# A change to a kernel

A Trainium2 kernel in Tile. Each change is traced through the code before it is run; then its result is given, and at the end why.

## The inputs

From the reference program:

~~~python
D_MODEL = 2048
BATCH = 1
SEQ = 512
DEPTH = 1
N_META = 16
BLOCK = 128
N_PAD = BLOCK - N_META
WINDOW = 128
ATT_HEADS = 16
ATT_KV_HEADS = 4
ATT_GROUP = ATT_HEADS // ATT_KV_HEADS
ATT_HEAD_DIM = D_MODEL // 32
ATT_WIDTH = ATT_HEADS * ATT_HEAD_DIM
ATT_KV_WIDTH = ATT_KV_HEADS * ATT_HEAD_DIM
ML_HEADS = 4
ML_V_DIM = D_MODEL // 8
ML_QK_DIM = ML_V_DIM // 2
ML_WIDTH = ML_HEADS * ML_V_DIM
ML_QK_WIDTH = ML_HEADS * ML_QK_DIM
CONV_WIDTH = 4
GATE_SOFTCAP = 15.0
IN_SIZES = (ATT_WIDTH, ATT_KV_WIDTH, ATT_KV_WIDTH,
            ML_QK_WIDTH, ML_QK_WIDTH, ML_WIDTH,
            ML_WIDTH, ML_HEADS, ML_HEADS)
IN_COLS = sum(IN_SIZES)
MIX_WIDTH = ATT_WIDTH + ML_WIDTH
D_FF = 4 * D_MODEL
N_BUCKETS = 32
MAX_DISTANCE = 128
EPS = 1e-6
NEG = -1e30
kernel_name = "hymba_swa_sink_mlstm_sqrelu"
_drawn_inputs = setup_inputs
def setup_inputs(seed: int = 0) -> dict:
    key = jax.random.key(seed)
    ks = jax.random.split(key, 16)
    f32 = jnp.float32
    nrm = lambda k, shape, s: jax.random.normal(k, shape, f32) * s
    return {
        "x": nrm(ks[0], (BATCH, SEQ, D_MODEL), 1.0),
        "meta_tokens": nrm(ks[1], (N_META, D_MODEL), 1.0),
        "w_in": nrm(ks[2], (DEPTH, D_MODEL, IN_COLS), D_MODEL ** -0.5),
        "conv_w": nrm(ks[3], (DEPTH, CONV_WIDTH, 2 * ML_QK_WIDTH), CONV_WIDTH ** -0.5),
        "conv_b": nrm(ks[4], (DEPTH, 2 * ML_QK_WIDTH), 0.01),
        "b_igate": nrm(ks[5], (DEPTH, ML_HEADS), 0.1),
        "b_fgate": jnp.linspace(3.0, 6.0, ML_HEADS, dtype=f32)[None] + nrm(ks[6], (DEPTH, ML_HEADS), 0.1),
        "attn_sinks": nrm(ks[7], (DEPTH, ATT_HEADS), 0.5),
        "rel_bias": nrm(ks[8], (N_BUCKETS, ATT_HEADS), 0.5),
        "mh_norm": 1.0 + nrm(ks[9], (DEPTH, ML_WIDTH), 0.02),
        "w_out": nrm(ks[10], (DEPTH, MIX_WIDTH, D_MODEL), MIX_WIDTH ** -0.5),
        "norm_mix": 1.0 + nrm(ks[11], (DEPTH, D_MODEL), 0.02),
        "norm_mlp": 1.0 + nrm(ks[12], (DEPTH, D_MODEL), 0.02),
        "w_up": nrm(ks[13], (DEPTH, D_MODEL, D_FF), D_MODEL ** -0.5),
        "w_down": nrm(ks[14], (DEPTH, D_FF, D_MODEL), D_FF ** -0.5),
        "norm_final": 1.0 + nrm(ks[15], (D_MODEL,), 0.02),
    }
def setup_inputs(seed=0):
    import zlib
    import numpy as np
    out = dict(_drawn_inputs(seed))
    spreads = {}
    factors = {'conv_b': 64.0,
     'b_igate': 25.133,
     'attn_sinks': 185.72,
     'mh_norm': 64.652,
     'norm_mix': 4.198,
     'norm_mlp': 10.885,
     'norm_final': 20.753}
    for name, (base, spread) in spreads.items():
        noise = np.random.default_rng([zlib.crc32(name.encode()), seed]).standard_normal(out[name].shape)
        drawn = base * np.exp(spread * noise) if base else spread * noise
        out[name] = __import__('jax').numpy.asarray(drawn.astype(out[name].dtype))
    for name, factor in factors.items():
        out[name] = (out[name] * factor).astype(out[name].dtype)
    return out
~~~

## The kernel

This version passes the check below. Parts that the changes do not touch are left out, as marked.

~~~python
import math
from contextlib import ExitStack
import numpy as np
import concourse.bass as bass
import concourse.tile as tile
from concourse import mybir
from concourse._compat import with_exitstack
F32 = mybir.dt.float32
F32R = mybir.dt.float32r
AF = mybir.ActivationFunctionType
ALU = mybir.AluOpType
PSUM = bass.MemoryType.PSUM
DRAM = bass.MemoryType.DRAM
P = 128
D = 2048
KT = D // P
SEQ = 512
NB = SEQ // P
META = 16
TOK = META + SEQ
HALF = TOK // 2
HEADS = 16
KV = 4
GRP = 4
HD = 64
MH = 4
MV = 256
FF = 8192
NBUCKET = 32
MAXDIST = 128
EPS = 1e-6
NEG = -1e30
NA0 = 4
WARM = 5
QB = 2
NQ = FF // P // 2
HTOK = SEQ // 2
NS_ = 3
FB = 6
MAN = {mybir.EngineType.PE}
ORDER = (0, 1, 5, 4, 6, 2, 3)
VL = 384
VM = 144
Q0, K0, V0, MQ0, MK0, MV0, MO0, G0 = 0, 1024, 1280, 1536, 2048, 2560, 3584, 4608
C_GMIX, C_GMLP, C_MH, C_CW, C_CB, C_SINK, C_GB, C_II = 0, 16, 32, 40, 72, 80, 96, 104
C_ID, C_TRI, C_MASK, C_ONE = 112, 240, 368, 496
C_N = 624
def q_columns():
    cols = []
    for ct in range(8):
        p, g = divmod(ct, GRP)
        for half in range(2):
            h = (2 * p + half) * GRP + g
            cols += list(range(h * HD, (h + 1) * HD))
    return np.array(cols)
# ... lines 56 to 71 left out
def hybrid_layer(ctx, tc, io, out):
    nc = tc.nc
    pe, act, dve, pool, sync = nc.tensor, nc.scalar, nc.vector, nc.gpsimd, nc.sync
    cpool = ctx.enter_context(tc.tile_pool(name="cpool", bufs=1))
    wpool = ctx.enter_context(tc.tile_pool(name="wpool", bufs=3))
    xpool = ctx.enter_context(tc.tile_pool(name="xpool", bufs=1))
    psum = ExitStack()
    gps = psum.enter_context(tc.tile_pool(name="gps", bufs=4, space=PSUM, reuse_waits="tile"))
    aps = psum.enter_context(tc.tile_pool(name="aps", bufs=4, space=PSUM, reuse_waits="tile"))
    dpool = ctx.enter_context(tc.tile_pool(name="dpool", bufs=1, space=DRAM))
    def bank(shape=(P, 512)):
        return gps.tile(list(shape), F32, tag="g", name="g")
    def abank(shape=(P, 512)):
        return aps.tile(list(shape), F32, tag="a", name="a")
    def xslot(i, shape):
        return xpool.tile(list(shape), F32R, tag=f"s{i}", name=f"s{i}")
    cst = cpool.tile([P, C_N], F32, name="cst")
# ... lines 89 to 96 left out
    mhalf = cpool.tile([P, 8], F32, name="mhalf")
    pool.memset(mhalf[:], -0.5)
    def split(dst_hi, dst_lo, src):
        act.copy(dst_hi, src)
        dve.tensor_tensor(out=dst_lo, in0=src, in1=dst_hi.bitcast(F32), op=ALU.subtract)
    def raw_tile():
        return wpool.tile([P, 2048], F32, tag="raw", name="raw", bufs=2)
    def hi_lo():
        hi = wpool.tile([P, 1024], F32R, tag="whi", name="whi")
        lo = wpool.tile([P, 1024], F32R, tag="wlo", name="wlo")
        return hi, lo
    def units(src):
        raw = raw_tile()
        sync.dma_start(out=raw[:], in_=src)
        for u in range(2):
            hi, lo = hi_lo()
            split(hi[:], lo[:], raw[:, u * 1024 : (u + 1) * 1024])
            yield hi, lo
    def rsqrt_mean(ssq, n, name, width, eps=None):
        v = cpool.tile([P, width], F32, name=name)
        if eps is None:
            pool.tensor_scalar(out=v[:], in0=ssq, scalar1=1.0 / n, scalar2=EPS, op0=ALU.mult, op1=ALU.add)
        else:
            pool.tensor_scalar(out=v[:], in0=ssq, scalar1=1.0 / n, scalar2=None, op0=ALU.mult)
            pool.tensor_tensor(out=v[:], in0=v[:], in1=eps, op=ALU.add)
        pool.tensor_tensor(out=v[:], in0=v[:], in1=mhalf[:, :width], op=ALU.pow)
        return v
    b1 = ExitStack()
    bpool = b1.enter_context(tc.tile_pool(name="bpool", bufs=1))
    qa = [bpool.tile([P, GRP, SEQ], F32, name=f"qa{p}") for p in range(2)]
    mq = bpool.tile([P, MH, SEQ], F32, name="mq")
    mk = bpool.tile([P, MH, TOK], F32, name="mk")
    rbc = bpool.tile([P, TOK], F32, name="rbc")
# ... lines 130 to 133 left out
        for u, (hi, lo) in enumerate(units(io["w1"][next(wtile)])):
# ... lines 135 to 144 left out
    def gemm_real():
        ps = bank()
        for u, (hi, lo) in enumerate(units(io["w1"][next(wtile)])):
            for j in range(8):
                kt = 8 * u + j
                wh, wl = hi[:, j * P : (j + 1) * P], lo[:, j * P : (j + 1) * P]
                xhr, xlr = xh[kt][:, META:], xl[kt][:, META:]
                pe.matmul(ps[:], wh, xhr, start=kt == 0, stop=False)
                pe.matmul(ps[:], wh, xlr, start=False, stop=False)
                pe.matmul(ps[:], wl, xhr, start=False, stop=kt == KT - 1)
        return ps
    groups = [(0, 1), (1, 1)] + [(k, 2) for k in range(2, KT, 2)]
    with tc.tile_pool(name="a0", bufs=1) as a0:
        ps0 = [bank() for _ in range(NA0)]
        warm = a0.tile([P, 256], F32, name="warm", tag="dg")
        dve.memset(warm[:], 0.0)
        act.copy(mhalf[:, :1], mhalf[:, 1:2])
        for _ in range(WARM):
            pe.matmul(ps0[0][:, :256], warm[:, :P], warm[:], start=True, stop=True)
        ssq = cpool.tile([P, NB + 1], F32, name="ssq")
        pool.memset(ssq[:], 1.0)
        def square_sums(b):
            n = P if b < NB else META
            xt = a0.tile([P, D], F32, name="xtok", bufs=2)
            sync.dma_start(out=xt[:n], in_=io["x"][b * P : (b + 1) * P] if b < NB else io["meta"])
            act.activation(xt[:n], xt[:n], AF.Square, accum_out=ssq[:n, b : b + 1])
        for k0, kn in groups:
            xr = a0.tile([P, kn, TOK], F32, name=f"xr{k0}")
# ... lines 173 to 203 left out
        dg = a0.tile([P, NB + 1, P], F32, name="dg", tag="dg")
# ... lines 205 to 213 left out
        rb = a0.tile([P, HEADS], F32, name="rb")
# ... lines 215 to 217 left out
        oh = a0.tile([P, VL + VM], F32, name="oh")
        sync.dma_start(out=oh[:], in_=io["oh"])
        vec = a0.tile([HEADS, VL + VM], F32, name="vec")
# ... lines 221 to 224 left out
        vdram = dpool.tile([HEADS, VL + VM], F32, name="vdram")
        sync.dma_start(out=vdram[:], in_=vec[:])
    def evac_q(ps, ct):
        p, g = divmod(ct, GRP)
        dve.scalar_tensor_tensor(
            out=qa[p][:, g], in0=ps[:], scalar=HD**-0.5, in1=rbc[:, META:], op0=ALU.mult, op1=ALU.mult
        )
    for ct in range(NA0):
        evac_q(ps0[ct], ct)
    def scale_rows(dst, ps):
        for s in range(2):
            sl = slice(s * HALF, (s + 1) * HALF)
            dve.tensor_tensor(out=dst[:, sl], in0=ps[s][:], in1=rbc[:, sl], op=ALU.mult)
    attn = ExitStack()
    apool = attn.enter_context(tc.tile_pool(name="apool", bufs=1, reuse_waits="tile"))
    vtok = apool.tile([P, NB, KV * HD], F32, name="vtok")
    vm = apool.tile([P, GRP, P], F32, name="vm")
    kz = {}
    def k_tile(p, ps):
        ks = apool.tile([P, TOK], F32, name="ks", tag="kv_t", bufs=1)
        scale_rows(ks, ps)
        for half in range(2):
            own, other = slice(half * HD, half * HD + HD), slice((1 - half) * HD, (1 - half) * HD + HD)
            zh, zl = (apool.tile([P, 832], F32R, name=f"kz{half}{i}") for i in range(2))
# ... lines 249 to 259 left out
    def v_tile(p):
        ps = gemm_wide()
        vs = apool.tile([P, TOK], F32, name="vs", tag="kv_t", bufs=1)
        vx = apool.tile([P, GRP, P], F32, name="vx", tag="pt", bufs=4)
# ... lines 264 to 278 left out
    def load_bias(p):
        b0 = apool.tile([P, 2 * GRP, 144], F32, name="b0")
        bb = apool.tile([P, 2 * GRP, 272], F32, name="bb")
        h0 = 2 * p * GRP
        W = VL + VM
        base = vdram[:]
        def win(off, pstep, n):
            return bass.AP(
                tensor=base.tensor, offset=base.offset + h0 * W + off,
                ap=[[pstep, P], [W, 2 * GRP], [1, n]],
            )
# ... lines 290 to 294 left out
    def attend(p, n):
# ... lines 296 to 299 left out
        pm = apool.tile([P, 2, GRP, META], F32, name="pm")
        m0 = 0 if n == 0 else 2 * P
        for half in range(2):
            kv = 2 * p + half
            pr = apool.tile([P, GRP, width], F32, name="pr", tag="pr", bufs=2)
            st = apool.tile([P, 5, GRP], F32, name="st", tag="st", bufs=4)
            mx, mn, es, den, rec = (st[:, i] for i in range(5))
            own, other = slice(half * HD, half * HD + HD), slice((1 - half) * HD, (1 - half) * HD + HD)
            qs = apool.tile([P, GRP, P], F32R, name="qs", tag="qs", bufs=QB)
# ... lines 309 to 341 left out
        for half in range(2):
# ... lines 343 to 345 left out
            own_t = apool.tile([P, GRP, P], F32, name="pt", tag="pt", bufs=4)
# ... lines 347 to 349 left out
            else:
                prev_t = apool.tile([P, GRP, P], F32, name="pt", tag="pt", bufs=4)
# ... lines 352 to 355 left out
                pts.append((own_t, prev_t))
        def keys(i, first, last):
            for half in range(2):
                c = (2 * p + half) * HD
                pe.matmul(
                    o[half * HD : half * HD + HD], vtok[:, n - i, c : c + HD],
                    pts[half][i][:].rearrange("p a b -> p (a b)"), start=first, stop=last,
                )
        def meta_keys(last):
            t = abank((P, P))
            pe.transpose(t[:], pm[:].rearrange("p a b c -> p (a b c)"), ident)
            pt = apool.tile([P, P], F32, name="pt", tag="pt", bufs=4)
            act.copy(pt[:], t[:])
            for g in range(GRP):
                pe.matmul(
                    o[:, g * P : (g + 1) * P], vm[:, g], pt[:], start=False, stop=last and g == GRP - 1
                )
# ... lines 373 to 377 left out
    def conv_tile(c):
        ps = gemm_wide()
        r = bpool.tile([P, TOK + 3], F32, name="cr", tag="cr", bufs=2)
        y = bpool.tile([P, TOK], F32, name="cy", tag="cy", bufs=1)
# ... lines 382 to 403 left out
    NS = NB + 1
    gt = {}
    def gate_tile():
        gr = bpool.tile([P, KT * 8], F32, name="gr")
        gw = bpool.tile([P, KT, 16], F32R, name="gw")
# ... lines 409 to 420 left out
        g16 = bpool.tile([16, TOK], F32, name="g16", tag="cy", bufs=1)
# ... lines 422 to 429 left out
        G = bpool.tile([P, NS, 8], F32, name="G")
# ... lines 431 to 438 left out
        def small(name):
            return bpool.tile([P, NS, MH], F32, name=name)
        li, lf, t1, t2, z, z2, acc = (small(f"gt{i}") for i in range(7))
# ... lines 442 to 462 left out
        cs = abank((P, 2, NS * MH))
        pe.matmul(cs[:, 0], tri, lf[:], start=True, stop=True)
        pe.matmul(cs[:, 1], ones, lf[:], start=True, stop=True)
        b_, cb, wc, eb = (bpool.tile([P, NS * MH], F32, name=n) for n in ("gb_", "gcb", "gwc", "geb"))
# ... lines 467 to 473 left out
    def open_mlstm(mpool):
        ml["pool"] = mpool
        ml["v"] = mpool.tile([P, NB, MH, MV + 1], F32, name="mv1")
        ml["vm"] = mpool.tile([META, MH, MV + 1], F32, name="mvm")
        ml["C"] = mpool.tile([P, MH, MV + 1], F32, name="C")
        dve.memset(ml["v"][:, :, :, MV:], 1.0)
        dve.memset(ml["vm"][:, :, MV:], 1.0)
    def mv_tile(c):
        h, half = divmod(c, 2)
        ps = gemm_wide()
        vs = ml["pool"].tile([P, TOK], F32, name="mvs", bufs=1)
        scale_rows(vs, ps)
        t = abank((P, NB, P))
        for b in range(NB):
            pe.transpose(t[:, b], vs[:, META + b * P : META + (b + 1) * P], ident)
        act.copy(ml["v"][:, :, h, half * P : (half + 1) * P], t[:])
        t = abank((META, P))
        pe.transpose(t[:], vs[:, :META], ident)
        act.copy(ml["vm"][:, h, half * P : (half + 1) * P], t[:])
    def state_update(s):
# ... lines 494 to 498 left out
        kw = ml["pool"].tile([P, MH, P], F32, name="kw", bufs=1)
        v = ml["vm"] if s == 0 else ml["v"][:, s - 1]
        C = ml["C"]
# ... lines 502 to 514 left out
    def mlstm_block(n):
        mp = ml["pool"]
        s = n + 1
        tok = slice(n * P, (n + 1) * P)
        ktok = slice(META + n * P, META + (n + 1) * P)
        db = mp.tile([P, MH, P], F32, name="db", bufs=1)
# ... lines 521 to 527 left out
        e = mp.tile([P, MH, P], F32, name="e", bufs=1)
        qs = mp.tile([P, MH, P], F32, name="qs", bufs=1)
# ... lines 530 to 541 left out
        num = mp.tile([P, MH, MV + 1], F32, name="num", bufs=1)
        st = mp.tile([P, 3, MH], F32, name="mst", bufs=2)
        junk = mp.tile([P, MV], F32, name="mjunk", bufs=1)
# ... lines 545 to 576 left out
    def hm_raw(c):
        h, half = divmod(c, 2)
        return mk[:, h, META:] if half else mq[:, h]
    def mo_evac(c, ps):
        g = ml["pool"].tile([P, SEQ], F32, name=f"mo{c}")
        dve.tensor_tensor(out=g[:], in0=ps[:], in1=rbc[:, META:], op=ALU.mult)
        act.activation(g[:], g[:], AF.Sigmoid)
        return g
# ... lines 585 to 601 left out
    open_mlstm(mls.enter_context(tc.tile_pool(name="mpool", bufs=1, reuse_waits="tile")))
# ... lines 603 to 624 left out
    NJ = 4
    KQ = KT // 2
    hd = [[dpool.tile([P, 2, 512], F32, name=f"hd{j}_{i}") for i in range(2)] for j in range(NJ)]
    NC = 8
    fdram = [[dpool.tile([P, 4, 2, HTOK], F32, name=f"fd{i}_{n}") for n in range(2)] for i in range(NQ // 2)]
    ssh = cpool.tile([P, NB, NJ], F32, name="ssh")
    def square_sum(junk, b, j, src):
        act.activation(junk, src, AF.Square, accum_out=ssh[:, b, j : j + 1])
    def tok_gemm(ps, stat, hi, lo, kts, first, last):
        for j, kt in enumerate(kts):
            wh, wl = hi[:, j * 512 : (j + 1) * 512], lo[:, j * 512 : (j + 1) * 512]
            for b in range(NB):
                a, c = stat(kt, b)
                pe.matmul(ps[b][:], a, wh, start=kt == first, stop=False)
                pe.matmul(ps[b][:], a, wl, start=False, stop=False)
                pe.matmul(ps[b][:], c, wh, start=False, stop=kt == last)
    def mix_stat(kt, b):
        t = slice(b * P, (b + 1) * P)
        return ah[kt][:, t], al[kt][:, t]
    b2s = ExitStack()
    b2 = b2s.enter_context(tc.tile_pool(name="b2", bufs=1, reuse_waits="tile"))
    yh, yl = {}, {}
    for p in ORDER:
        for j in range(2):
            yh[p, j] = b2.tile([P, 2, HTOK], F32R, name=f"yh{p}_{j}")
            yl[p, j] = b2.tile([P, 2, HTOK], F32R, name=f"yl{p}_{j}")
    def sum_tile():
        return b2.tile([P, 1024], F32, name="s", tag="s", bufs=NS_)
    def operand(src):
        w = hi_lo()
        split(w[0][:], w[1][:], src)
        return w
    def w_sum(dst, in0, in1, op):
        dve.tensor_tensor(out=dst[:], in0=in0, in1=in1, op=op)
    def up_quad(quad):
        raws = []
        for i in range(2):
            if quad % 2:
                raw = b2b.tile([P, 2048], F32, name=f"raw{i}")
# ... lines 664 to 669 left out
        s1, s2, s3, s4 = (sum_tile() for _ in range(4))
        nb = abank if quad % 2 else bank
        def product(p, w, out, q0=0, q1=KQ, start=True):
            for q in range(q0, q1):
                wh, wl = (t[:, q * P : (q + 1) * P] for t in w)
                ah_, al_ = yh[p, q // 2][:, q % 2], yl[p, q // 2][:, q % 2]
                pe.matmul(out, wh, ah_, start=start and q == 0, stop=False, skip_group_check=True)
                pe.matmul(out, wh, al_, start=False, stop=False, skip_group_check=True)
                pe.matmul(out, wl, ah_, start=False, stop=q == KQ - 1, skip_group_check=True)
        if quad == 0:
# ... lines 680 to 699 left out
            d = b2b.tile([P, 4, HTOK], F32, name="d", bufs=2)
            v = b2b.tile([P, 4, HTOK], F32, name="fs")
# ... lines 702 to 709 left out
        else:
            X, B = nb((P, HTOK)), nb((P, 2, HTOK))
            W, Q = B[:, 0], B[:, 1]
            d = b2b.tile([P, 4, HTOK], F32, name="d", bufs=2)
# ... lines 714 to 735 left out
        fs = b2b.tile([P, 4, HTOK], F32, name="fs")
# ... lines 737 to 743 left out
    with tc.tile_pool(name="b2a", bufs=1, reuse_waits="tile") as b2a:
        for j in range(NJ):
# ... lines 746 to 748 left out
            for r in range(4):
                for u, (hi, lo) in enumerate(units(io["w2"][j, r])):
                    k0 = 4 * r + 2 * u
                    tok_gemm(ps, mix_stat, hi, lo, (k0, k0 + 1), 0, KT - 1)
                hs.append(b2a.tile([P, 512], F32, name=f"hs{r}", bufs=2))
                sync.dma_start(out=hs[r][:], in_=io["x"][r * P : (r + 1) * P, cols])
                if j > 0:
                    pool.tensor_scalar(
                        out=hs[r][:], in0=hs[r][:], scalar1=sc[:, r : r + 1], scalar2=1.0, op0=ALU.mult, op1=ALU.mult
                    )
            y = b2a.tile([P, 4, SEQ], F32, name="y")
            if j == 0:
                for b in range(NB):
                    dve.tensor_tensor(out=hs[b][:], in0=ps[b][:], in1=hs[b][:], op=ALU.add)
                    square_sum(y[:, 3], b, j, hs[b][:])
                sc = rsqrt_mean(ssh[:, :, 0], 512, "sc", NB)
                for b in range(NB):
                    dve.tensor_scalar(
                        out=hs[b][:], in0=hs[b][:], scalar1=sc[:, b : b + 1], scalar2=None, op0=ALU.mult
                    )
                epss = cpool.tile([P, NB], F32, name="epss")
                pool.tensor_tensor(out=epss[:], in0=sc[:], in1=sc[:], op=ALU.mult)
                pool.tensor_tensor(out=ssh[:, :, 0], in0=ssh[:, :, 0], in1=epss[:], op=ALU.mult)
                pool.tensor_scalar(out=epss[:], in0=epss[:], scalar1=EPS, scalar2=None, op0=ALU.mult)
            else:
                for b in range(NB):
                    dve.scalar_tensor_tensor(
                        out=hs[b][:], in0=ps[b][:], scalar=sc[:, b : b + 1], in1=hs[b][:], op0=ALU.mult, op1=ALU.add
                    )
            for b in range(NB):
                sync.dma_start(out=hd[j][b // 2][:, b % 2], in_=hs[b][:])
            ts = [abank((P, NB, P)) for _ in range(4)]
            def transposes(i, bs):
                for b in bs:
                    pe.transpose(ts[i][:, b], hs[b][:, i * P : (i + 1) * P], ident)
            if j == NJ - 1:
                with tc.manual_schedule(engines=MAN):
                    next(first_quad)
# ... lines 787 to 791 left out
                    next(first_quad)
            else:
                for i in range(4):
                    transposes(i, range(NB))
            for i in range(4):
                kt = 4 * j + i
                src = ts[i][:].rearrange("p a b -> p (a b)")
                act.activation(y[:, i], src, AF.Copy, scale=gmlp[:, kt : kt + 1])
            if j >= 2:
                for i, p in enumerate(ORDER):
                    yh[p, j] = xslot(4 * i + 2 * (j - 2), (P, 2, HTOK))
                    yl[p, j] = xslot(4 * i + 2 * (j - 2) + 1, (P, 2, HTOK))
            y11, y12 = y[:, 0:2, :HTOK], y[:, 0:2, HTOK:]
            y21, y22 = y[:, 2:4, :HTOK], y[:, 2:4, HTOK:]
            t1, t2, t4 = (b2a.tile([P, 2, HTOK], F32, name=f"t{i}")[:] for i in range(3))
            t3 = y12
            split(yh[0, j][:], yl[0, j][:], y11)
            split(yh[1, j][:], yl[1, j][:], y21)
            split(yh[2, j][:], yl[2, j][:], y22)
            dve.tensor_tensor(out=t1, in0=y12, in1=y11, op=ALU.subtract)
            dve.tensor_tensor(out=t2, in0=y22, in1=t1, op=ALU.subtract)
            dve.tensor_tensor(out=t4, in0=y21, in1=t2, op=ALU.subtract)
            dve.tensor_tensor(out=t3, in0=y22, in1=y12, op=ALU.subtract)
            for p, src in ((4, t1), (3, t4), (6, t3), (5, t2)):
                split(yh[p, j][:], yl[p, j][:], src)
            if j > 0:
                for b in range(NB):
                    square_sum(y[:, 3], b, j, hs[b][:])
    ss2 = cpool.tile([P, NB], F32, name="ss2")
    dve.tensor_reduce(out=ss2[:], in_=ssh[:], op=ALU.add, axis=mybir.AxisListType.X)
    rstd2 = rsqrt_mean(ss2[:], D, "rstd2", NB, epss[:])
    r2 = cpool.tile([P, NB], F32, name="r2")
    pool.tensor_tensor(out=r2[:], in0=rstd2[:], in1=rstd2[:], op=ALU.mult)
    pool.tensor_tensor(out=r2[:], in0=r2[:], in1=sc[:], op=ALU.mult)
    i2 = cpool.tile([P, NB], F32, name="i2")
    dve.reciprocal(i2[:], r2[:])
    pool.tensor_tensor(out=epss[:], in0=epss[:], in1=i2[:], op=ALU.mult)
    pool.tensor_tensor(out=epss[:], in0=epss[:], in1=i2[:], op=ALU.mult)
    with tc.tile_pool(name="b2b", bufs=1, reuse_waits="tile") as b2b:
        for _ in first_quad:
            pass
        for quad in range(1, NQ):
            for _ in up_quad(quad):
                pass
            if quad <= NJ * NB:
                j, b = divmod(quad - 1, NB)
                res = b2b.tile([P, 512], F32, name="res")
                sync.dma_start(out=res[:], in_=hd[j][b // 2][:, b % 2])
                act.activation(res[:], res[:], AF.Copy, scale=i2[:, b : b + 1])
                sync.dma_start(out=hd[j][b // 2][:, b % 2], in_=res[:])
    b2s.close()
    psum.close()
    FPOS = (0, 1, 7, 3, 4, 5, 6, 2)
    BLOCKS = [(c, jj) for c in range(NC) for jj in range(2)]
    STEPS = 14
    UNITS = 24
    XU = (14, 15) + tuple(range(14))
    b3f = ctx.enter_context(tc.tile_pool(name="b3f", bufs=1, reuse_waits="tile"))
    b3r = ctx.enter_context(tc.tile_pool(name="b3r", bufs=1, reuse_waits="tile"))
    b3 = ctx.enter_context(tc.tile_pool(name="b3", bufs=1, reuse_waits="tile"))
    dps = ctx.enter_context(tc.tile_pool(name="dps", bufs=1, space=PSUM, reuse_waits="tile"))
    def unit_slot(k, n, shape, dt=F32R):
        k %= UNITS
        if k < 16:
            i = 2 * XU[k] + n
            return xpool.tile(list(shape), dt, tag=f"s{i}", name=f"s{i}")
        return b3r.tile(list(shape), dt, tag=f"r{k}_{n}", name=f"r{k}_{n}")
    def f_buffer():
        return b3f.tile([P, 512], F32, tag="fu", name="fu", bufs=FB)
    keys_ = [(c, p, h) for c in range(NC) for p in ORDER for h in range(2)]
    loaded, unit = {}, {}
    def load_units(n):
        for k in range(len(loaded), min(n, len(keys_))):
            c, p, h = keys_[k]
            pos = FPOS.index(p)
            loaded[k] = f_buffer()
            sync.dma_start(
                out=loaded[k][:].rearrange("p (a b) -> p a b", a=2), in_=fdram[2 * c + h][pos // 4][:, pos % 4]
            )
    def next_units(n):
        for k in range(len(unit), min(len(unit) + n, len(keys_))):
            load_units(k + FB)
            unit[keys_[k]] = hi, lo = [unit_slot(k, n, (P, 512)) for n in range(2)]
            split(hi[:], lo[:], loaded[k][:])
    wts, ws, ops, cs, bks = {}, {}, {}, {}, {}
    def load_rows0(B, n):
        c, jj = BLOCKS[B]
        raw = raw_tile()
        sync.dma_start(out=raw[:], in_=io["w4"][c, jj, 0, n])
        for h in range(2):
            wts[B, "y11" if n == 0 else "y12", h] = raw[:, h * 1024 : (h + 1) * 1024]
    def load_rows1(B):
        c, jj = BLOCKS[B]
        for n in range(2):
            for h in range(2):
                raw = b3f.tile([P, 1024], F32, tag="rh", name="rh", bufs=5)
                sync.dma_start(out=raw[:], in_=io["w4"][c, jj, 1, n, :, h * 1024 : (h + 1) * 1024])
                wts[B, "y21" if n == 0 else "y22", h] = raw[:]
    SUM = {"t1": ("y12", "y11"), "t2": ("y22", "t1"), "t3": ("y12", "y22"), "t4": ("y21", "t2")}
    SUM_AT = {0: ("t1", 1), 1: ("t2", 0), 2: ("t2", 1), 5: ("t3", 0), 6: ("t3", 1), 9: ("t4", 0), 10: ("t4", 1)}
    SRC = ("y11", "y21", "t2", "t1", "t3", "y22", "t4")
    def weight_sum(B, t, h):
        dst = b3.tile([P, 1024], F32, name="s", tag="s", bufs=4)
        in0, in1 = (wts[B, n, h] for n in SUM[t])
        dve.tensor_tensor(out=dst[:], in0=in0, in1=in1, op=ALU.subtract)
        wts[B, t, h] = dst[:]
    def weight_operand(g):
        if g < STEPS * len(BLOCKS):
            B, m = divmod(g, STEPS)
            ops[g] = operand(wts[B, SRC[m // 2], m % 2])
    def quarter(B, name):
        cs[B, name] = b3.tile([P, 2, 512], F32, name=name, tag=name)
        return cs[B, name]
    def product(g):
        B, m = divmod(g, STEPS)
        c, h, i = BLOCKS[B][0], m % 2, m // 2
        if i == 0 and h == 0:
            bks[B] = [dps.tile([P, 2, 512], F32, name=n, tag=n, bufs=2 if n == "X" else 1) for n in "XWQ"]
        out = bks[B][(0, 1, 0, 2, 0, 2, 0)[i]]
        first, last = h == 0 and i in (0, 1, 3), h == 1
        wh, wl = ops.pop(g)
        hi, lo = unit[c, ORDER[i], h]
        for t in range(2):
            for q in range(2):
                a, a2 = (x[:, q * HTOK + t * P : q * HTOK + (t + 1) * P] for x in (hi, lo))
                cols = slice(q * 512, (q + 1) * 512)
                pe.matmul(out[:, t], a, wh[:, cols], start=first and q == 0, stop=False, skip_group_check=True)
                pe.matmul(out[:, t], a, wl[:, cols], start=False, stop=False, skip_group_check=True)
                pe.matmul(out[:, t], a2, wh[:, cols], start=False, stop=last and q == 1, skip_group_check=True)
    h1, nfs = {}, []
    def load_h1(j):
        for b in range(NB):
            h1[b, j] = unit_slot(len(keys_) + 2 * j + b // 2, b % 2, (P, 512), F32)
            sync.dma_start(out=h1[b, j][:], in_=hd[j][b // 2][:, b % 2])
    def add_mlp(src, b, j, norm=True):
        h = h1[b, j][:]
        dve.tensor_tensor(out=h, in0=src, in1=h, op=ALU.add)
        square_sum(junk[:], b, j, h)
        if norm:
            dve.tensor_tensor(out=h, in0=h, in1=nfs[j][:], op=ALU.mult)
    def done(B, row, col):
        c, jj = BLOCKS[B]
        src, j = cs[B, f"c{row}{col}"], 2 * jj + col
        if c < NC - 1:
            pool.dma_start(out=hd[j][row][:], in_=src[:], accum_op=ALU.add)
        else:
            for t in range(2):
                add_mlp(src[:, t], 2 * row + t, j)
    def step(g):
        B, m = divmod(g, STEPS)
        c = BLOCKS[B][0]
        lastB = B == len(BLOCKS) - 1
        X, W, Q = bks[B]
        if m == 0 and B > 0:
            act.copy(quarter(B - 1, "c10")[:], bks[B - 1][0][:])
            done(B - 1, 1, 0)
        elif m == 2:
            act.copy(quarter(B, "c00")[:], X[:])
        elif m == 6:
            act.copy(quarter(B, "c01")[:], X[:])
        elif m == 8:
            act.copy(quarter(B, "c10")[:], Q[:])
        elif m == 10:
            act.copy(quarter(B, "c11")[:], X[:])
        if m in SUM_AT:
            weight_sum(B, *SUM_AT[m])
        elif m == 13 and not lastB:
            weight_sum(B + 1, "t1", 0)
        weight_operand(g + 2)
        for mm, row, col, src in ((4, 0, 0, W), (11, 1, 1, None), (12, 0, 1, Q)):
            if m == mm:
                d = cs[B, f"c{row}{col}"]
                dve.tensor_tensor(
                    out=d[:], in0=d[:], in1=src[:] if src is not None else cs[B, "c10"][:], op=ALU.add
                )
                done(B, row, col)
        next_units({0: 1, 3: 2, 7: 2, 8: 2}.get(m, 0))
        if not lastB:
            if m in (1, 7):
                load_rows0(B + 1, m // 7)
            elif m == 11:
                load_rows1(B + 1)
        if c == NC - 1:
            j = {0: 0, 4: 1}.get(m)
            if j is not None:
                load_h1(2 * (B % 2) + j)
    load_units(FB)
    load_rows0(0, 0)
    load_rows0(0, 1)
    load_rows1(0)
    junk = b3.tile([P, 512], F32, name="junk")
    with tc.manual_schedule(engines={mybir.EngineType.PE, mybir.EngineType.Activation, mybir.EngineType.DVE}):
        next_units(2)
        weight_operand(0)
        next_units(2)
        weight_sum(0, "t1", 0)
        weight_operand(1)
        next_units(4)
        for g in range(STEPS * len(BLOCKS)):
            if g == STEPS * (len(BLOCKS) - 2):
                nfs += [f_buffer() for _ in range(NJ)]
                for j in range(NJ):
                    sync.dma_start(out=nfs[j][:], in_=io["nf"][:, j * 512 : (j + 1) * 512])
            product(g)
            step(g)
    X = bks[len(BLOCKS) - 1][0]
    for b in range(NB):
        tok = slice(b * P, (b + 1) * P)
        if b >= 2:
            add_mlp(X[:, b - 2], b, 2, False)
        s1 = b3.tile([P, 1], F32, name=f"s1_{b}")
        dve.tensor_reduce(out=s1[:], in_=ssh[:, b], op=ALU.add, axis=mybir.AxisListType.X)
        r = rsqrt_mean(s1[:], D, f"rf{b}", 1, epss[:, b : b + 1])
        for j in (0, 1):
            h = h1[b, j][:]
            act.activation(h, h, AF.Copy, scale=r[:])
            act.dma_start(out=out[tok, j * 512 : (j + 1) * 512], in_=h)
        for j in (3, 2):
            h = h1[b, j][:]
            if b >= 2 and j == 2:
                dve.scalar_tensor_tensor(out=h, in0=h, scalar=r[:], in1=nfs[j][:], op0=ALU.mult, op1=ALU.mult)
            else:
                dve.tensor_scalar(out=h, in0=h, scalar1=r[:], scalar2=None, op0=ALU.mult)
            sync.dma_start(out=out[tok, j * 512 : (j + 1) * 512], in_=h)
def layouts(inputs):
    a = {k: np.asarray(v) for k, v in inputs.items()}
    f32 = np.float32
    x = a["x"][0]
    w_in = a["w_in"][0]
    xt = np.concatenate([a["meta_tokens"], x], axis=0).T.reshape(KT, P, TOK).transpose(1, 0, 2)
    cols = q_columns()
    def kslab(w):
        return w.reshape(KT, P, -1).transpose(1, 0, 2)
    wa = kslab(w_in[:, Q0 + cols[: NA0 * P]])
    tiles = [w_in[:, s : s + P] for s in (K0, V0)]
    tiles += [w_in[:, Q0 + cols[ct * P : (ct + 1) * P]] for ct in range(NA0, 8)]
    tiles += [w_in[:, s + P : s + 2 * P] for s in (K0, V0)]
    tiles += [w_in[:, MQ0 + i * P : MQ0 + (i + 1) * P] for i in range(8)]
    tiles += [w_in[:, MV0 + i * P : MV0 + (i + 1) * P] for i in range(8)]
    tiles += [w_in[:, MO0 + i * P : MO0 + (i + 1) * P] for i in range(8)]
    w1 = np.stack([kslab(t).reshape(P, 2048) for t in tiles])
    wg = kslab(w_in[:, G0 : G0 + 8]).reshape(P, KT * 8)
    w_out = a["w_out"][0]
    w_out = np.concatenate([w_out[cols], w_out[1024:]], axis=0)
    w2 = w_out.reshape(4, 4, P, 4, 512).transpose(3, 0, 2, 1, 4).reshape(4, 4, P, 2048)
    w3 = a["w_up"][0].reshape(4, 2, 2, P, NQ, 2, P)
    w3 = [[w3[:, kh, :, :, :, i].transpose(3, 2, 0, 1, 4).reshape(NQ, P, 1024) for kh in range(2)] for i in range(2)]
    w3 = np.stack(
        [np.concatenate([w3[0][0], w3[0][1]], axis=2), np.concatenate([w3[1][1], w3[1][0]], axis=2)], axis=1
    )
    w4 = a["w_down"][0].reshape(8, 4, 2, P, 2, 2, 512).transpose(0, 4, 2, 5, 3, 1, 6).reshape(8, 2, 2, 2, P, 2048)
    cst = np.zeros((P, C_N), f32)
    s = np.arange(P)
    cst[:, C_ID : C_ID + P] = np.eye(P, dtype=f32)
    causal = s[:, None] <= s[None, :]
    cst[:, C_TRI : C_TRI + P] = causal
    cst[:, C_MASK : C_MASK + P] = np.where(causal, f32(0.0), f32(NEG))
    cst[:, C_ONE : C_ONE + P] = 1.0
    cst[:16, C_II : C_II + 8] = np.concatenate([np.eye(8, dtype=f32)] * 2)
    cst[:, C_GMIX : C_GMIX + KT] = a["norm_mix"][0].reshape(KT, P).T
    cst[:, C_GMLP : C_GMLP + KT] = a["norm_mlp"][0].reshape(KT, P).T
    cst[:, C_MH : C_MH + 8] = a["mh_norm"][0].reshape(8, P).T
    cst[:, C_CW : C_CW + 32] = a["conv_w"][0].reshape(4, 8, P).transpose(2, 1, 0).reshape(P, 32)
    cst[:, C_CB : C_CB + 8] = a["conv_b"][0].reshape(8, P).T
    cst[:, C_SINK : C_SINK + HEADS] = a["attn_sinks"][0][None]
    cst[:, C_GB : C_GB + 4] = a["b_igate"][0][None]
    cst[:, C_GB + 4 : C_GB + 8] = a["b_fgate"][0][None]
    nf = np.broadcast_to(a["norm_final"][None], (P, D))
    arrays = dict(
        x=x, meta=a["meta_tokens"], xt=xt, wa=wa, w1=w1, wg=wg, w2=w2, w3=w3, w4=w4,
        cst=cst, nf=nf, rel_bias=a["rel_bias"], oh=distance_onehot(),
    )
    return {k: np.ascontiguousarray(v) for k, v in arrays.items()}
def kernel(**inputs):
    import concourse.bacc as _bacc
    from concourse.bass_utils import run_bass_kernel_spmd as _run
    nc = _bacc.Bacc("TRN2", target_bir_lowering=False, num_devices=1)
    arrays, io = {}, {}
    for name, v in layouts(inputs).items():
        arrays[f"in_{name}_dram"] = v
        io[name] = nc.dram_tensor(
            f"in_{name}_dram", v.shape, mybir.dt.from_np(v.dtype), kind="ExternalInput"
        ).ap()
    out = nc.dram_tensor("out_0_dram", (SEQ, D), F32, kind="ExternalOutput").ap()
    with tile.TileContext(nc, schedule_with_timeline_sim=True) as tc:
        hybrid_layer(tc, io, out)
    r = _run(nc, [arrays], core_ids=[0])
    return r.results[0]["out_0_dram"].reshape(1, SEQ, D)
~~~

## The check

Each version is built for the chip and then run in the instruction-level simulator with its race detector on. The run must end, and the outputs must be finite and agree with the reference within bounds. A version can fail by a data race, a semaphore race, a deadlock, NaN or inf, wrong values, a read of memory that it has not written, or a refusal by the build. The simulator fills memory that was never written with NaN and refuses most reads of bytes that still belong to an earlier tile. Tile gives a tile its slot at its first write; tiles of one tag take their slots in the order in which the code first writes them, while other ready work may be reordered; a deadlock over slots is found when the kernel is built. The race detector takes semaphore waits and drains, with what follows from them, as order. Queue order serves between TensorE's matmuls and transposes, except in the row-tile case below; on another engine it does not order a compute instruction's write after an earlier compute instruction's read, whatever the distance. It also counts as data races, when nothing orders them, two engines on one PSUM bank and 32-partition quadrant, reads included; two matmuls from different row tiles of one tiling mode into one bank and quadrant; and two Pool instructions in which different Q7 cores both read or both write the same 16 partitions, the cores being counted from each operand's start partition. A wait on an engine's compute instruction covers its earlier compute instructions. Most reads of SBUF or PSUM bytes last written under another tensor's name are refused, padding included.

## Change 1, to the kernel above

~~~diff
--- before.py
+++ after.py
@@ -827,6 +827,32 @@
     dve.reciprocal(i2[:], r2[:])
     pool.tensor_tensor(out=epss[:], in0=epss[:], in1=i2[:], op=ALU.mult)
     pool.tensor_tensor(out=epss[:], in0=epss[:], in1=i2[:], op=ALU.mult)
+    FPOS = (0, 1, 7, 3, 4, 5, 6, 2)
+    BLOCKS = [(c, jj) for c in range(NC) for jj in range(2)]
+    STEPS = 14
+    UNITS = 24
+    XU = (14, 15) + tuple(range(14))
+    b3r = []
+    def unit_slot(k, n, shape, dt=F32R):
+        k %= UNITS
+        if k < 16:
+            i = 2 * XU[k] + n
+            return xpool.tile(list(shape), dt, tag=f"s{i}", name=f"s{i}")
+        return b3r[0].tile(list(shape), dt, tag=f"r{k}_{n}", name=f"r{k}_{n}")
+    keys_ = [(c, p, h) for c in range(NC) for p in ORDER for h in range(2)]
+    loaded, unit = {}, {}
+    def load_unit(k, buf):
+        c, p, h = keys_[k]
+        pos = FPOS.index(p)
+        sync.dma_start(out=buf[:].rearrange("p (a b) -> p a b", a=2), in_=fdram[2 * c + h][pos // 4][:, pos % 4])
+    def split_unit(k, buf):
+        unit[keys_[k]] = hi, lo = [unit_slot(k, n, (P, 512)) for n in range(2)]
+        split(hi[:], lo[:], buf[:])
+    def early_unit(buf):
+        k = len(loaded)
+        loaded[k] = buf
+        load_unit(k, buf)
+        split_unit(k, buf)
     with tc.tile_pool(name="b2b", bufs=1, reuse_waits="tile") as b2b:
         for _ in first_quad:
             pass
@@ -836,43 +862,31 @@
             if quad <= NJ * NB:
                 j, b = divmod(quad - 1, NB)
                 res = b2b.tile([P, 512], F32, name="res")
-                sync.dma_start(out=res[:], in_=hd[j][b // 2][:, b % 2])
-                act.activation(res[:], res[:], AF.Copy, scale=i2[:, b : b + 1])
-                sync.dma_start(out=hd[j][b // 2][:, b % 2], in_=res[:])
+                pool.dma_start(out=res[:], in_=hd[j][b // 2][:, b % 2])
+                pool.tensor_scalar(
+                    out=res[:], in0=res[:], scalar1=i2[:, b : b + 1], scalar2=1.0, op0=ALU.mult, op1=ALU.mult
+                )
+                pool.dma_start(out=hd[j][b // 2][:, b % 2], in_=res[:])
+            elif quad in (20, 23):
+                res = b2b.tile([P, 512], F32, name="res")
+                early_unit(res)
     b2s.close()
     psum.close()
-    FPOS = (0, 1, 7, 3, 4, 5, 6, 2)
-    BLOCKS = [(c, jj) for c in range(NC) for jj in range(2)]
-    STEPS = 14
-    UNITS = 24
-    XU = (14, 15) + tuple(range(14))
     b3f = ctx.enter_context(tc.tile_pool(name="b3f", bufs=1, reuse_waits="tile"))
-    b3r = ctx.enter_context(tc.tile_pool(name="b3r", bufs=1, reuse_waits="tile"))
+    b3r.append(ctx.enter_context(tc.tile_pool(name="b3r", bufs=1, reuse_waits="tile")))
     b3 = ctx.enter_context(tc.tile_pool(name="b3", bufs=1, reuse_waits="tile"))
+    b3s = ctx.enter_context(tc.tile_pool(name="b3s", bufs=1, reuse_waits="tile"))
     dps = ctx.enter_context(tc.tile_pool(name="dps", bufs=1, space=PSUM, reuse_waits="tile"))
-    def unit_slot(k, n, shape, dt=F32R):
-        k %= UNITS
-        if k < 16:
-            i = 2 * XU[k] + n
-            return xpool.tile(list(shape), dt, tag=f"s{i}", name=f"s{i}")
-        return b3r.tile(list(shape), dt, tag=f"r{k}_{n}", name=f"r{k}_{n}")
     def f_buffer():
         return b3f.tile([P, 512], F32, tag="fu", name="fu", bufs=FB)
-    keys_ = [(c, p, h) for c in range(NC) for p in ORDER for h in range(2)]
-    loaded, unit = {}, {}
     def load_units(n):
         for k in range(len(loaded), min(n, len(keys_))):
-            c, p, h = keys_[k]
-            pos = FPOS.index(p)
             loaded[k] = f_buffer()
-            sync.dma_start(
-                out=loaded[k][:].rearrange("p (a b) -> p a b", a=2), in_=fdram[2 * c + h][pos // 4][:, pos % 4]
-            )
+            load_unit(k, loaded[k])
     def next_units(n):
         for k in range(len(unit), min(len(unit) + n, len(keys_))):
             load_units(k + FB)
-            unit[keys_[k]] = hi, lo = [unit_slot(k, n, (P, 512)) for n in range(2)]
-            split(hi[:], lo[:], loaded[k][:])
+            split_unit(k, loaded[k])
     wts, ws, ops, cs, bks = {}, {}, {}, {}, {}
     def load_rows0(B, n):
         c, jj = BLOCKS[B]
@@ -890,61 +904,57 @@
     SUM = {"t1": ("y12", "y11"), "t2": ("y22", "t1"), "t3": ("y12", "y22"), "t4": ("y21", "t2")}
     SUM_AT = {0: ("t1", 1), 1: ("t2", 0), 2: ("t2", 1), 5: ("t3", 0), 6: ("t3", 1), 9: ("t4", 0), 10: ("t4", 1)}
     SRC = ("y11", "y21", "t2", "t1", "t3", "y22", "t4")
+    LASTB = len(BLOCKS) - 1
+    LAST = STEPS * LASTB
+    LAST_ORDER = (0, 1, 5, 4, 2, 6, 3)
+    LAST_SUM_AT = {0: ("t2", 0), 1: ("t2", 1), 7: ("t3", 0), 8: ("t3", 1), 9: ("t4", 0), 10: ("t4", 1)}
+    LAST_SRC = ("y11", "y21", "t2", "t1", "y22", "t3", "t4")
     def weight_sum(B, t, h):
-        dst = b3.tile([P, 1024], F32, name="s", tag="s", bufs=4)
+        dst = b3s.tile([P, 1024], F32, name="s", tag="s", bufs=4)
         in0, in1 = (wts[B, n, h] for n in SUM[t])
         dve.tensor_tensor(out=dst[:], in0=in0, in1=in1, op=ALU.subtract)
         wts[B, t, h] = dst[:]
     def weight_operand(g):
         if g < STEPS * len(BLOCKS):
             B, m = divmod(g, STEPS)
-            ops[g] = operand(wts[B, SRC[m // 2], m % 2])
+            ops[g] = operand(wts[B, (LAST_SRC if B == LASTB else SRC)[m // 2], m % 2])
     def quarter(B, name):
         cs[B, name] = b3.tile([P, 2, 512], F32, name=name, tag=name)
         return cs[B, name]
-    def product(g):
+    def product(g, ts=(0, 1), hs=None):
         B, m = divmod(g, STEPS)
-        c, h, i = BLOCKS[B][0], m % 2, m // 2
-        if i == 0 and h == 0:
+        c, i = BLOCKS[B][0], m // 2
+        if m == 0:
             bks[B] = [dps.tile([P, 2, 512], F32, name=n, tag=n, bufs=2 if n == "X" else 1) for n in "XWQ"]
-        out = bks[B][(0, 1, 0, 2, 0, 2, 0)[i]]
-        first, last = h == 0 and i in (0, 1, 3), h == 1
-        wh, wl = ops.pop(g)
-        hi, lo = unit[c, ORDER[i], h]
-        for t in range(2):
-            for q in range(2):
-                a, a2 = (x[:, q * HTOK + t * P : q * HTOK + (t + 1) * P] for x in (hi, lo))
-                cols = slice(q * 512, (q + 1) * 512)
-                pe.matmul(out[:, t], a, wh[:, cols], start=first and q == 0, stop=False, skip_group_check=True)
-                pe.matmul(out[:, t], a, wl[:, cols], start=False, stop=False, skip_group_check=True)
-                pe.matmul(out[:, t], a2, wh[:, cols], start=False, stop=last and q == 1, skip_group_check=True)
-    h1, nfs = {}, []
-    def load_h1(j):
-        for b in range(NB):
-            h1[b, j] = unit_slot(len(keys_) + 2 * j + b // 2, b % 2, (P, 512), F32)
-            sync.dma_start(out=h1[b, j][:], in_=hd[j][b // 2][:, b % 2])
-    def add_mlp(src, b, j, norm=True):
-        h = h1[b, j][:]
-        dve.tensor_tensor(out=h, in0=src, in1=h, op=ALU.add)
-        square_sum(junk[:], b, j, h)
-        if norm:
-            dve.tensor_tensor(out=h, in0=h, in1=nfs[j][:], op=ALU.mult)
-    def done(B, row, col):
-        c, jj = BLOCKS[B]
-        src, j = cs[B, f"c{row}{col}"], 2 * jj + col
-        if c < NC - 1:
-            pool.dma_start(out=hd[j][row][:], in_=src[:], accum_op=ALU.add)
+        if B == LASTB:
+            if m == 8:
+                bks[B].append(dps.tile([P, 2, 512], F32, name="X", tag="X", bufs=2))
+            p, n, start = LAST_ORDER[i], (0, 1, 0, 2, 3, 0, 1)[i], i in (0, 1, 3, 4, 6)
         else:
-            for t in range(2):
-                add_mlp(src[:, t], 2 * row + t, j)
+            p, n, start = ORDER[i], (0, 1, 0, 2, 0, 2, 0)[i], i in (0, 1, 3)
+        out = bks[B][n]
+        for t in ts:
+            for h in hs or (m % 2,):
+                wh, wl = ops[g - g % 2 + h]
+                hi, lo = unit[c, p, h]
+                for q in range(2):
+                    a, a2 = (x[:, q * HTOK + t * P : q * HTOK + (t + 1) * P] for x in (hi, lo))
+                    cols = slice(q * 512, (q + 1) * 512)
+                    pe.matmul(
+                        out[:, t], a, wh[:, cols], start=start and h == q == 0, stop=False, skip_group_check=True
+                    )
+                    pe.matmul(out[:, t], a, wl[:, cols], start=False, stop=False, skip_group_check=True)
+                    pe.matmul(out[:, t], a2, wh[:, cols], start=False, stop=h == q == 1, skip_group_check=True)
+    def add(dst, src):
+        dve.tensor_tensor(out=dst, in0=dst, in1=src, op=ALU.add)
+    def accumulate(B, row, col):
+        pool.dma_start(out=hd[2 * BLOCKS[B][1] + col][row][:], in_=cs[B, f"c{row}{col}"][:], accum_op=ALU.add)
     def step(g):
         B, m = divmod(g, STEPS)
-        c = BLOCKS[B][0]
-        lastB = B == len(BLOCKS) - 1
         X, W, Q = bks[B]
         if m == 0 and B > 0:
             act.copy(quarter(B - 1, "c10")[:], bks[B - 1][0][:])
-            done(B - 1, 1, 0)
+            accumulate(B - 1, 1, 0)
         elif m == 2:
             act.copy(quarter(B, "c00")[:], X[:])
         elif m == 6:
@@ -955,64 +965,135 @@
             act.copy(quarter(B, "c11")[:], X[:])
         if m in SUM_AT:
             weight_sum(B, *SUM_AT[m])
-        elif m == 13 and not lastB:
+        elif m == 13:
             weight_sum(B + 1, "t1", 0)
         weight_operand(g + 2)
-        for mm, row, col, src in ((4, 0, 0, W), (11, 1, 1, None), (12, 0, 1, Q)):
+        if B == LASTB - 1 and m == 13:
+            weight_sum(B + 1, "t1", 1)
+        for mm, row, col in ((4, 0, 0), (11, 1, 1), (12, 0, 1)):
             if m == mm:
-                d = cs[B, f"c{row}{col}"]
-                dve.tensor_tensor(
-                    out=d[:], in0=d[:], in1=src[:] if src is not None else cs[B, "c10"][:], op=ALU.add
-                )
-                done(B, row, col)
-        next_units({0: 1, 3: 2, 7: 2, 8: 2}.get(m, 0))
-        if not lastB:
-            if m in (1, 7):
-                load_rows0(B + 1, m // 7)
-            elif m == 11:
-                load_rows1(B + 1)
-        if c == NC - 1:
-            j = {0: 0, 4: 1}.get(m)
-            if j is not None:
-                load_h1(2 * (B % 2) + j)
+                add(cs[B, f"c{row}{col}"][:], (W if m == 4 else Q if m == 12 else cs[B, "c10"])[:])
+                accumulate(B, row, col)
+        next_units({0: 1, 1: B == 0, 2: B == 0, 3: 2, 7: 2, 8: 2}.get(m, 0))
+        if m in (1, 7):
+            load_rows0(B + 1, m // 7)
+        elif m == 11:
+            load_rows1(B + 1)
+    h1, nfs, last_sq = {}, [], {}
+    def load_nf():
+        for j in range(NJ):
+            nfs.append(f_buffer())
+            sync.dma_start(out=nfs[j][:], in_=io["nf"][:, j * 512 : (j + 1) * 512])
+            act.activation(nfs[j][:], nfs[j][:], AF.Copy, scale=float(D) ** 0.5)
+    def load_h1(row, j):
+        for b in (2 * row, 2 * row + 1):
+            h1[b, j] = unit_slot(len(keys_) + 2 * j + b // 2, b % 2, (P, 512), F32)[:]
+            sync.dma_start(out=h1[b, j], in_=hd[j][row][:, b % 2])
+    def load_quarter(row, col):
+        d = quarter(LASTB, f"c{row}{col}")
+        sync.dma_start(out=d[:], in_=hd[2 + col][row][:])
+        for t in range(2):
+            h1[2 * row + t, 2 + col] = d[:, t]
+    def squares(row, j):
+        for b in (2 * row, 2 * row + 1):
+            square_sum(junk[:], b, j, h1[b, j])
+    def weigh(row, j):
+        for b in (2 * row, 2 * row + 1):
+            dve.tensor_tensor(out=h1[b, j], in0=h1[b, j], in1=nfs[j][:], op=ALU.mult)
+    def last_step(m):
+        X, W, Q = bks[LASTB][:3]
+        if m == 0:
+            act.copy(quarter(LASTB - 1, "c10")[:], bks[LASTB - 1][0][:])
+            accumulate(LASTB - 1, 1, 0)
+            load_h1(0, 0)
+            load_quarter(0, 1)
+            load_quarter(1, 1)
+            load_h1(1, 1)
+            load_h1(0, 1)
+            load_h1(1, 0)
+            load_quarter(1, 0)
+        elif m == 2:
+            act.copy(quarter(LASTB, "c00")[:], X[:])
+        if m in LAST_SUM_AT and m < 9:
+            weight_sum(LASTB, *LAST_SUM_AT[m])
+        if m < 12:
+            weight_operand(LAST + m + 2)
+        if m in LAST_SUM_AT and m >= 9:
+            weight_sum(LASTB, *LAST_SUM_AT[m])
+        for mm, row, j in ((1, 0, 0), (3, 1, 1), (4, 0, 1), (7, 1, 0), (10, 0, 2)):
+            if m == mm:
+                squares(row, j)
+        for mm, row, j in ((2, 0, 0), (5, 1, 1), (5, 0, 1), (11, 1, 0)):
+            if m == mm:
+                weigh(row, j)
+        if m == 4:
+            d = cs[LASTB, "c00"]
+            add(d[:], W[:])
+            pool.dma_start(out=hd[2][0][:], in_=d[:], accum_op=ALU.add)
+            load_quarter(0, 0)
+        elif m in (6, 8, 10):
+            add(cs[LASTB, "c01"][:], (X if m == 6 else Q if m == 8 else bks[LASTB][3])[:])
+        elif m == 11:
+            add(cs[LASTB, "c11"][:], Q[:])
+    def finish(b):
+        tok = slice(b * P, (b + 1) * P)
+        v = b3.tile([P, 1], F32, name=f"v{b}")
+        pool.tensor_tensor(out=v[:], in0=last_sq[b][:], in1=part[b][:], op=ALU.add)
+        pool.tensor_tensor(out=v[:], in0=v[:], in1=mhalf[:, :1], op=ALU.pow)
+        for j in (0, 1):
+            act.activation(h1[b, j], h1[b, j], AF.Copy, scale=v[:])
+            act.dma_start(out=out[tok, j * 512 : (j + 1) * 512], in_=h1[b, j])
+        for j in (2, 3):
+            h = h1[b, j]
+            if b >= 2 and j == 3:
+                dve.tensor_scalar(out=h, in0=h, scalar1=v[:], scalar2=None, op0=ALU.mult)
+            else:
+                dve.scalar_tensor_tensor(out=h, in0=h, scalar=v[:], in1=nfs[j][:], op0=ALU.mult, op1=ALU.mult)
+            sync.dma_start(out=out[tok, j * 512 : (j + 1) * 512], in_=h)
+    part = {}
+    def partial(b):
+        part[b] = b3.tile([P, 1], F32, name=f"part{b}")
+        dve.tensor_reduce(out=part[b][:], in_=ssh[:, b], op=ALU.add, axis=mybir.AxisListType.X)
+    def last_square(b, j):
+        last_sq[b] = b3.tile([P, 1], F32, name=f"sq{b}")
+        act.activation(junk[:], h1[b, j], AF.Square, accum_out=last_sq[b][:])
     load_units(FB)
     load_rows0(0, 0)
     load_rows0(0, 1)
     load_rows1(0)
     junk = b3.tile([P, 512], F32, name="junk")
     with tc.manual_schedule(engines={mybir.EngineType.PE, mybir.EngineType.Activation, mybir.EngineType.DVE}):
-        next_units(2)
         weight_operand(0)
-        next_units(2)
         weight_sum(0, "t1", 0)
         weight_operand(1)
-        next_units(4)
-        for g in range(STEPS * len(BLOCKS)):
-            if g == STEPS * (len(BLOCKS) - 2):
-                nfs += [f_buffer() for _ in range(NJ)]
-                for j in range(NJ):
-                    sync.dma_start(out=nfs[j][:], in_=io["nf"][:, j * 512 : (j + 1) * 512])
+        next_units(3)
+        for g in range(LAST):
             product(g)
             step(g)
-    X = bks[len(BLOCKS) - 1][0]
-    for b in range(NB):
-        tok = slice(b * P, (b + 1) * P)
-        if b >= 2:
-            add_mlp(X[:, b - 2], b, 2, False)
-        s1 = b3.tile([P, 1], F32, name=f"s1_{b}")
-        dve.tensor_reduce(out=s1[:], in_=ssh[:, b], op=ALU.add, axis=mybir.AxisListType.X)
-        r = rsqrt_mean(s1[:], D, f"rf{b}", 1, epss[:, b : b + 1])
-        for j in (0, 1):
-            h = h1[b, j][:]
-            act.activation(h, h, AF.Copy, scale=r[:])
-            act.dma_start(out=out[tok, j * 512 : (j + 1) * 512], in_=h)
-        for j in (3, 2):
-            h = h1[b, j][:]
-            if b >= 2 and j == 2:
-                dve.scalar_tensor_tensor(out=h, in0=h, scalar=r[:], in1=nfs[j][:], op0=ALU.mult, op1=ALU.mult)
-            else:
-                dve.tensor_scalar(out=h, in0=h, scalar1=r[:], scalar2=None, op0=ALU.mult)
-            sync.dma_start(out=out[tok, j * 512 : (j + 1) * 512], in_=h)
+            if g == LAST - STEPS + 3:
+                load_nf()
+        for row, j in ((0, 3), (1, 2)):
+            b = slice(2 * row, 2 * row + 2)
+            pool.tensor_scalar(out=ssh[:, b, j], in0=epss[:, b], scalar1=float(D), scalar2=None, op0=ALU.mult)
+        for m in range(STEPS - 2):
+            product(LAST + m)
+            last_step(m)
+    X, W = bks[LASTB][:2]
+    add(cs[LASTB, "c11"][:], X[:])
+    add(cs[LASTB, "c10"][:], X[:])
+    squares(1, 3)
+    weigh(1, 3)
+    for b in range(2):
+        partial(b)
+        last_square(b, 3)
+        finish(b)
+    for b in range(2, NB):
+        partial(b)
+    for t in range(2):
+        product(LAST + 12, (t,), (0, 1))
+        add(cs[LASTB, "c10"][:, t], W[:, t])
+        last_square(2 + t, 2)
+        finish(2 + t)
 def layouts(inputs):
     a = {k: np.asarray(v) for k, v in inputs.items()}
     f32 = np.float32
~~~

### Trace

1. Hunks in diff order.
 - `FPOS` to `unit_slot`, `keys_`, `loaded`, `unit` move above `b2b`. `b3r` becomes a list, and `load_unit`, `split_unit`, `early_unit` are new.
 - Residual scaling moves to Pool (`res`, `hd`). Quads 20 and 23 call `early_unit(res)`, tags s28 to s31.
 - `b3s` pool takes tag `s`. `load_units` and `next_units` use the helpers.
 - `LAST`, `LAST_ORDER`, `LAST_SUM_AT`, `LAST_SRC` are new. `product` takes `ts`, `hs`, and a second `X` PSUM tile in the last block.
 - `step` always accumulates into `hd`, and its unit counts change.
 - `load_nf`, `load_quarter`, `squares`, `weigh`, `last_step`, `finish`, `partial`, `last_square` are new, and `load_h1` now takes `row`: tags `fu`, `c..`, r16 to r19, and `ssh`.
 - The main sequence has `next_units(3)`, `load_nf()` after one step, the last block and the tail.

2. Early units. k = 0 reads `fdram[0][0][:, 0]` and k = 1 reads `fdram[1][0][:, 0]`. The layout of `w4` (FF index (c*4 + a)*2 + i) makes fdram[0] quads 0 and 1, and fdram[1] quads 2 and 3. The writing lines in `up_quad` are left out, but quads 20 and 23 come well after those. Slots: `XU[0]` = 14 gives s28, s29, and `XU[1]` = 15 gives s30, s31. The printed `xslot` calls for `yh`, `yl` reach at most 4*6+2+1 = 27, so the live operands are not displaced. `b3r[0]` is used only for k%24 >= 16, after the append. This closes.

3. Residual scaling on Pool. `pool.tensor_scalar(... scalar1=i2[:, b : b + 1], scalar2=1.0 ...)` has SBUF operands only, and the Trainium skill bars GpSimd from PSUM. Both DMAs are uncast, legal on the Pool queue. Tile orders load, scale and store through `res`. Closed.

4. Last block algebra. The regular block gives c00 = P0+P1, c01 = P0+P5+P4+P2, c11 = P0+P5+P6+P4, c10 = P0+P5+P6+P3. In the last block n = (0,1,0,2,3,0,1): X takes P0, P5, then P6 at m 10 and 11; W takes P1, then P3 with a fresh start; Q takes P4; the second X takes P2. c01 adds X at m=6 (P0+P5), Q at 8, second X at 10. c11 adds Q at 11 and X later. c10 adds X, then W per t. All sums match. `start and h == q == 0` starts a bank only at h=0, q=0; each `out[:, t]` is one 2 KiB bank, so no start clears another sum. PSUM stays at 4+2+2 banks; the second X follows block 14's X, last read by the copy at m=0.

5. Weight sums, tag `s`, 4 buffers. In the last block t2 halves come at m 0, 1, t3 at 7, 8, t4 at 9, 10 after that step's operand. t1 halves are finished by operands at m 4, 5, and t3_0 by operand 10 at m=8, t3_1 by operand 11 at m=9. So at t4_0 the live sums are t2_0 and t2_1 only. Operands 12 and 13 follow t4_0 and t4_1. With operand 11 still in use, three hi/lo buffers suffice. Closed.

6. Norm. `ssh` holds D*epss in (row 0, j 3) and (row 1, j 2). The other three columns come from `squares`; the missing square is `last_sq`. v is (sum + D*eps)^-0.5 and `nfs` carries sqrt(D). Each h1 gets `nfs` exactly once. Closed.

7. Unit supply. Two early, three from `next_units(3)`: 5. Block 0: m=0 gives 6, m=1 gives 7 (`B == 0` is 1), m=2 gives 8, m=3 gives 10, m=7 gives 12, m=8 gives 14. Product 10 needs unit 10, present after m=8. Block 2 starts at 21 and product 7 needs unit 21, present at 24. After block 13: 14 + 13*7 = 105. Block 14: m=0 gives 106, m=3 gives 108, m=7 gives 110, m=8 gives 112, which is 8*7*2. No missing key.

8. Does `load_nf` fit in tag `fu`? `f_buffer` has `bufs=FB`, with FB = 6. The call stands at `g == LAST - STEPS + 3` = 210 - 14 + 3 = 199: block 14, m = 3, after `step(199)`. Splits made then: units 0 to 107. In `next_units`, `load_units(k + FB)` for k = 107 asks for min(113, 112), so all 112 are loaded. Units 108, 109, 110, 111 are loaded and unsplit: 4 of 6 slots. nfs[0] and nfs[1] take the other two, and stay live until `weigh` or `finish`.

9. nfs[2] then has no slot until `split_unit(108, ...)` has read its buffer. That split is in `next_units` at block 14, m = 7, g = 203. Its first half is `act.copy(dst_hi, src)` on ScalarE; the DVE subtraction reads the result.

10. Can that copy run before nfs[2] arrives? `load_nf` also emits `act.activation(nfs[j][:], nfs[j][:], AF.Copy, scale=float(D) ** 0.5)` on ScalarE at g = 199, inside `tc.manual_schedule(engines={... Activation ...})`, which keeps ScalarE in the written order. The Trainium skill's tensor-engine page calls the ScalarE queue strict FIFO. So ScalarE waits at nfs[2]'s scaling for the DMA; the DMA waits for unit 108's buffer; that buffer waits for an `act.copy` behind the scaling. Taking a buffer from 109 to 111 is no help, as those copies are later still, and nfs[0], nfs[1] are released only in the tail. The cycle is closed.

11. Test against the old code: it took four buffers at g = 196, with DMAs only and no ScalarE instruction. Splits at m 0, 3, 7 could run and free slots, so the DMA wait resolved. The new ScalarE scaling is what closes the loop. At m = 8 all units would be split, so the excess exists only because of the point of the call.

12. Remaining places. `load_h1` uses k = 112 to 115, %24 = 16 to 19, r16 to r19, whose last units (88 to 91) are of c = 6 and are finished. `load_quarter(0, 0)` follows the accumulate through the same `hd[2][0]`, which Tile orders. Neither adds an earlier fault.

13. Weighing. Steps 2 to 7 and 12 close. Steps 8 to 10 give a slot cycle fixed by the written ScalarE order, needing 8 buffers where 6 exist, found on every schedule when the build allocates. The remaining doubt is whether the manual schedule holds ScalarE strictly to written order. The forecast is a deadlock over tag `fu`.

Verdict before the run: it deadlocks (chance of passing: 7 in 100).

### Result

The version deadlocked.

~~~text
DeadlockException: Deadlock detected!
Tile rh_18634 (needed by I-18635, InstDMACopy from kernel.py::902) is waiting for a slot of tag 'rh' (without tag= or offset=, a tile's tag is its name) of pool 'b3f' (bufs=5); all of that tag's slots are held by rh_18316, rh_18318, rh_18320, rh_18322, rh_18632.
Tile raw_18548 (needed by I-18549, InstDMACopy from kernel.py::894) is waiting for a slot of tag 'raw' (without tag= or offset=, a tile's tag is its name) of pool 'wpool' (bufs=2); all of that tag's slots are held by raw_18228, raw_18408.
Tile fu_18462 (needed by I-18463, InstDMACopy from kernel.py::986) is waiting for a slot of tag 'fu' (without tag= or offset=, a tile's tag is its name) of pool 'b3f' (bufs=6); all of that tag's slots are held by fu_18248, fu_18254, fu_18384, fu_18446, fu_18456, fu_18459.
If the tiles on a line above must be live at the same time, raise bufs= for their tag or give some of them another tag.
  line 1157, in kernel: with tile.TileContext(nc, schedule_with_timeline_sim=True) as tc:
~~~

## Trying a fix

Steps 8 to 10 of the trace found this. `fu_18462` is `nfs[2]`; `fu_18456` and `fu_18459` are `nfs[0]` and `nfs[1]`, and the other four holders are units 108 to 111. The `raw` and `rh` waits are later loads stalled behind it. The call must follow step 204's splits.

~~~diff
--- before.py
+++ after.py
@@ -1071,5 +1071,5 @@
             product(g)
             step(g)
-            if g == LAST - STEPS + 3:
+            if g == LAST - STEPS + 8:
                 load_nf()
         for row, j in ((0, 3), (1, 2)):
~~~

After step 204 all 112 units have their split written before the four scalings, so every `fu` reader precedes them on ScalarE and four of six slots suffice. No later `f_buffer` call exists, and `weigh` first needs `nfs[0]` at step 2 of the last block. The order of `s`, `rh`, `raw` and `X` slots also closes on recount. The remaining risk is a fault in the new last block or tail that the deadlock hid, such as a race or an ordering problem. Chance of passing: 85 in 100.

The patched version passed the check.

The run confirms the forecast: the slot cycle is gone and no second fault appears under the check (the patched version was not run on a chip). The patch cures the fault; it gives up starting the `nf` loads five steps earlier. "The call must follow step 204's splits" is too strong: after step 203 two units and four `nfs` fill exactly six slots. "every `fu` reader precedes them on ScalarE" is also false: `dve.tensor_tensor` in `split` reads the buffer too.

## Why change 1 failed

The deciding rule is in the code and the check: `tc.manual_schedule` keeps ScalarE in the written order, and a new tile of a full tag waits for the last reader of an older one, so that reader must not stand behind an instruction that needs the new tile. The earlier kernel loaded `nfs` by DMA alone. No ScalarE instruction on those tiles stood ahead of the splits, which could run and free the slots.

On a chip. The build stops while the instructions are being ordered, so no program exists and nothing reaches a chip.

The trace in hindsight. The forecast was right, and by the real cause: steps 8 to 10 decided it. One statement in step 10 is false: "nfs[0], nfs[1] are released only in the tail". Their last reads are `weigh` calls in `last_step`: m = 5 for `nfs[1]`, m = 11 for `nfs[0]`, both in the last block; either is still after the blocked copy, so the cycle stands. The first run agrees with the written ScalarE order that step 13 doubted, and the patched version passes with only the call moved. Step 2 rested partly on the left-out lines of `up_quad`.

To carry over. When a load into a shared ring of buffers gains an instruction on an engine kept in written order, count the buffers still held there and the free ones. If the new loads need more than are free, check that no read that must free a slot for them has to wait, on that engine or through another, for the added instruction.
